# A change to a kernel

A Trainium2 kernel in Tile for eight cores. Each change is traced through the code before it is run; then its result is given, and at the end why.

## The inputs

From the reference program:

~~~python
D_MODEL = 2048
BATCH = 1
SEQ = 256
DEPTH = 1
N_MIXERS = 3
CHUNK = 128
A_WIDTH = D_MODEL
A_HEADS = 8
A_HEAD_DIM = A_WIDTH // A_HEADS
B_WIDTH = D_MODEL
B_GROUPS = 4
B_GROUP_DIM = B_WIDTH // B_GROUPS
POOL_WINDOWS = (2, 4, 8, 16)
C_WIDTH = D_MODEL
CONV_WIDTH = 31
N_EXPERTS = 16
N_GROUPS = 4
EXPERTS_PER_GROUP = N_EXPERTS // N_GROUPS
TOP_K = 2
D_EXPERT = D_MODEL // 2
EXPERT_BLOCK = 128
RMS_EPS = 1e-6
LN_EPS = 1e-5
kernel_name = 'hybrid_gmlp_pool_conformer_grouped_moe'
_drawn_inputs = setup_float32
def setup_float32(seed: int = 0) -> dict:
    key = jax.random.key(0)
    ks = iter(jax.random.split(key, 32))
    nrm = lambda shape, scale: jax.random.normal(next(ks), shape, jnp.float32) * scale
    na, nb, nc = (len(range(m, DEPTH, N_MIXERS)) for m in range(N_MIXERS))
    out_scale = (2.0 * DEPTH) ** -0.5
    return {
        'x': nrm((BATCH, SEQ, D_MODEL), 1.0),
        'norm_mix_g': 1.0 + nrm((DEPTH, D_MODEL), 0.05),
        'norm_ffn_g': 1.0 + nrm((DEPTH, D_MODEL), 0.05),
        'final_g': 1.0 + nrm((D_MODEL,), 0.05),
        'a_w_in': nrm((na, D_MODEL, 2 * A_WIDTH), D_MODEL ** -0.5),
        'a_v_gain': 1.0 + nrm((na, A_WIDTH), 0.05),
        'a_w_s': nrm((na, A_HEADS, CHUNK, CHUNK), 0.5 * CHUNK ** -0.5),
        'a_b_s': 1.0 + nrm((na, A_HEADS, CHUNK), 0.1),
        'a_w_out': nrm((na, A_WIDTH, D_MODEL), A_WIDTH ** -0.5 * out_scale),
        'b_w_in': nrm((nb, D_MODEL, B_WIDTH), D_MODEL ** -0.5),
        'b_w_grp': nrm((nb, B_GROUPS, B_GROUP_DIM, B_GROUP_DIM), B_GROUP_DIM ** -0.5),
        'b_b_grp': nrm((nb, B_GROUPS, B_GROUP_DIM), 0.02),
        'b_scale': 1.0 + nrm((nb, B_WIDTH), 0.1),
        'b_w_out': nrm((nb, B_WIDTH, D_MODEL), B_WIDTH ** -0.5 * out_scale),
        'c_w_in': nrm((nc, D_MODEL, 2 * C_WIDTH), D_MODEL ** -0.5),
        'c_dw_w': nrm((nc, CONV_WIDTH, C_WIDTH), CONV_WIDTH ** -0.5),
        'c_dw_b': nrm((nc, C_WIDTH), 0.02),
        'c_ln_g': 1.0 + nrm((nc, C_WIDTH), 0.05),
        'c_ln_b': nrm((nc, C_WIDTH), 0.02),
        'c_w_out': nrm((nc, C_WIDTH, D_MODEL), C_WIDTH ** -0.5 * out_scale),
        'router_w': nrm((D_MODEL, N_EXPERTS), D_MODEL ** -0.5),
        'router_b': nrm((N_EXPERTS,), 0.01),
        'moe_w_gate': nrm((DEPTH, N_EXPERTS, D_MODEL, D_EXPERT), D_MODEL ** -0.5),
        'moe_w_up': nrm((DEPTH, N_EXPERTS, D_MODEL, D_EXPERT), D_MODEL ** -0.5),
        'moe_w_down': nrm((DEPTH, N_EXPERTS, D_EXPERT, D_MODEL), D_EXPERT ** -0.5 * out_scale),
    }
def setup_float32(seed=0):
    import zlib
    import numpy as np
    out = dict(_drawn_inputs(seed))
    spreads = {}
    factors = {}
    for name, (base, spread) in spreads.items():
        noise = np.random.default_rng([zlib.crc32(name.encode()), seed]).standard_normal(out[name].shape)
        drawn = base * np.exp(spread * noise) if base else spread * noise
        out[name] = __import__('jax').numpy.asarray(drawn.astype(out[name].dtype))
    for name, factor in factors.items():
        out[name] = (out[name] * factor).astype(out[name].dtype)
    return out
def setup_inputs():
    return {k: jnp.asarray(v).astype(jnp.bfloat16) for k, v in setup_float32(0).items()}
~~~

## The kernel

This version passes the check below. Lines that stand in the diff are not repeated here, as marked.

~~~python
import concourse.bass as bass
import concourse.tile as tile
from concourse import mybir
F32 = mybir.dt.float32
BF = mybir.dt.bfloat16
ALU = mybir.AluOpType
ACTF = mybir.ActivationFunctionType
AX = mybir.AxisListType
ALL = ("core_a", "core_b", "hbm")
# ... lines 10 to 15 stand in the diff
        "a_w_s": (None, ALL, None, None),
        "a_b_s": (None, ALL, None),
        "a_v_gain": (None, ALL),
        "router_w": (ALL, None),
        "moe_w_gate": (None, ALL, None, None),
        "moe_w_up": (None, ALL, None, None),
        "moe_w_down": (None, ALL, None, None),
    }
def kernel(tc, ins, outs):
    nc = tc.nc
# ... lines 26 to 31 stand in the diff
            return sb.tile(shape, dt, name=name)
        def big(shape, name):
# ... lines 34 to 89 stand in the diff
            onesf = tl([128, 128], F32, "onesf")
# ... lines 91 to 167 stand in the diff
            wsS = tl([128, 2, 128], BF, "wsS")
# ... lines 169 to 268 stand in the diff
                pg = pst("mm", [128, 2, 2 * W], F32, 4)
                for q in range(2):
# ... lines 271 to 292 stand in the diff
                    pg = pst("mm", [128, 2, W], F32, 4)
                    pu = pst("mm", [128, 2, W], F32, 4)
                    for q in range(2):
                        for pp, nm in ((pg, "g"), (pu, "u")):
# ... lines 297 to 345 stand in the diff
~~~

## The check

Each version is built for the chip and then run in the instruction-level simulator with its race detector on. The run must end, and the outputs must be finite and agree with the reference within bounds. A version can fail by a data race, a semaphore race, a deadlock, NaN or inf, wrong values, a read of memory that it has not written, or a refusal by the build. The simulator fills memory that was never written with NaN and refuses most reads of bytes that still belong to an earlier tile. Tile gives a tile its slot at its first write; tiles of one tag take their slots in the order in which the code first writes them, while other ready work may be reordered; a deadlock over slots is found when the kernel is built.

## Change 1, to the kernel above

~~~diff
--- before.py
+++ after.py
@@ -10,6 +10,7 @@
 GROUPS = [list(range(8))]
 W = 96
 EPS = 1e-6
+BLOCKS = [(0, 512), (512, 512), (1024, 512), (1536, 256), (1792, 256)]
 def input_shard_spec():
     return {
         "a_w_out": (None, None, ALL),
@@ -26,6 +27,7 @@
     V, A, P, T, S = nc.vector, nc.scalar, nc.gpsimd, nc.tensor, nc.sync
     x = ins["x"][0]
     out = outs[0]
+    NB = len(BLOCKS)
     with tc.sbuf_pool(name="sb", bufs=1) as sb, tc.sbuf_pool(name="wr", bufs=15) as wr, \
             tc.psum_pool(name="ps", bufs=1) as ps:
         def tl(shape, dt, name):
@@ -34,56 +36,40 @@
             return wr.tile(shape, BF, name=name, tag="wpiece")
         def pst(tag, shape, dt=F32, bufs=2):
             return ps.tile(shape, dt, name=tag, tag=tag, bufs=bufs)
-        bufs_out = {}
         ssq_all = tl([128, 8, 2], F32, "ssq_all")
         gall = tl([128, 8, 2, 256], BF, "gall")
         rall = tl([128, 8, 34], F32, "rall")
         hall = tl([128, 2, 8, 256], BF, "hall")
-        a2a = [tl([128, 8, 128], BF, f"a2a{j}") for j in range(4)]
-        fall = tl([128, 8, 2, 4, 64], BF, "fall")
-        fssq = tl([128, 8, 2], F32, "fssq")
+        a2a = [tl([128, 8, 2, w // 8], BF, f"a2a{j}") for j, (_, w) in enumerate(BLOCKS)]
+        fall = [tl([128, 8, 2 * (w // 8) + (4 if j == NB - 1 else 0)], BF, f"fall{j}") for j, (_, w) in enumerate(BLOCKS)]
         with tc.collective(
             replica_groups=GROUPS,
-            shared_outs=[ssq_all[:], gall[:], rall[:], hall[:], *[t[:] for t in a2a], fall[:], fssq[:]],
-            sems=10,
+            shared_outs=[ssq_all[:], gall[:], rall[:], hall[:], *[t[:] for t in a2a], *[t[:] for t in fall]],
+            sems=4 + 2 * NB,
         ) as cc:
             sems = list(cc.sems)
             def bcast(dst, src, dst_full, **kw):
                 s = sems.pop()
                 n = cc.remote_dma_broadcast_einops(dst, src, remote_sem=s, **kw)
                 cc.wait_inc(s, n, acquire=[dst_full])
+            A.preload_act_table(ACTF.Gelu_apprx_tanh)
+            cst = tl([36, 128], BF, "cst")
             xt = big([128, 2, 2048], "xt")
-            for c in range(2):
-                S.dma_start(out=xt[:, c, :], in_=x[c * 128:(c + 1) * 128, :])
+            S.dma_start(out=xt[:, 0, :], in_=x[0:128, :])
+            A.dma_start(out=cst[0:16, :], in_=ins["norm_mix_g"][0].rearrange("(k p) -> k p", p=128))
+            S.dma_start(out=xt[:, 1, :], in_=x[128:256, :])
             pid = S.partition_id()
             wv = big([128, 16, 256], "wv")
             wu = big([128, 16, 256], "wu")
             wo = big([128, 16, 256], "wo")
             w_in = ins["a_w_in"][0]
-            S.dma_start(out=wv[:], in_=w_in[:, bass.ds(pid * 256 + 2048, 256)].rearrange("(k p) f -> p k f", p=128))
+            for h in range(2):
+                S.dma_start(out=wv[:, h * 8:h * 8 + 8, :], in_=w_in[h * 1024:(h + 1) * 1024, bass.ds(pid * 256 + 2048, 256)].rearrange("(k p) f -> p k f", p=128))
             S.dma_start(out=wu[:], in_=w_in[:, bass.ds(pid * 256, 256)].rearrange("(k p) f -> p k f", p=128))
             S.dma_start(out=wo[:], in_=ins["a_w_out"][0].rearrange("(k p) f -> p k f", p=128))
             xs = tl([128, 2, 256], BF, "xs")
             S.dma_start(out=xs[:], in_=x[:, bass.ds(pid * 256, 256)].rearrange("(c p) f -> p c f", p=128))
-            gmix = tl([128, 16], BF, "gmix")
-            gffn = tl([128, 16], BF, "gffn")
-            gffn_c = tl([128, 2], BF, "gffn_c")
-            ws = tl([128, 128], BF, "ws")
-            bsb = tl([128, 128], BF, "bsb")
-            gain = tl([128, 2], BF, "gain")
-            rw = tl([128, 2, 16], BF, "rw")
-            rb = tl([128, 16], BF, "rb")
-            gfin = tl([128, 4, 64], BF, "gfin")
-            with nc.allow_non_contiguous_dma(reason="small vectors"):
-                A.dma_start(out=gmix[:], in_=ins["norm_mix_g"][0].rearrange("(k p) -> p k", p=128))
-                A.dma_start(out=ws[:], in_=ins["a_w_s"][0, 0])
-                A.dma_start(out=bsb[:], in_=ins["a_b_s"][0].partition_broadcast(128) if False else ins["a_b_s"][0, 0:1, :].to_broadcast([128, 128]))
-                A.dma_start(out=gain[:], in_=ins["a_v_gain"][0].rearrange("(k p) -> p k", p=128))
-                A.dma_start(out=rw[:], in_=ins["router_w"][:, :].rearrange("(k p) f -> p k f", p=128))
-                A.dma_start(out=rb[:], in_=ins["router_b"][:].unsqueeze(0).to_broadcast([128, 16]))
-                A.dma_start(out=gffn[:], in_=ins["norm_ffn_g"][0].rearrange("(k p) -> p k", p=128))
-                S.dma_start(out=gffn_c[:], in_=ins["norm_ffn_g"][0, bass.ds(pid * 256, 256)].rearrange("(k p) -> p k", p=128))
-                S.dma_start(out=gfin[:], in_=ins["final_g"][:].rearrange("(j s f) -> s j f", j=4, s=8)[bass.ds(pid, 1)].to_broadcast([128, 4, 64]))
+            S.dma_start(out=cst[34:36, :], in_=ins["norm_ffn_g"][0, bass.ds(pid * 256, 256)].rearrange("(k p) -> k p", p=128))
             ident = tl([128, 128], BF, "ident")
             identf = tl([128, 128], F32, "identf")
             ones = tl([128, 128], BF, "ones")
@@ -91,77 +77,126 @@
             ustrict = tl([128, 128], BF, "ustrict")
             tmask = tl([128, 128], F32, "tmask")
             iota = tl([128, 128], F32, "iota")
-            lm4 = tl([128, 4, 4], F32, "lm4")
+            iotar = tl([128, 128], F32, "iotar")
+            ntl4 = tl([128, 4, 4], F32, "ntl4")
             nhalf = tl([128, 2], F32, "nhalf")
-            V.memset(nhalf[:], -0.5)
             V.memset(onesf[:], 1.0)
             V.memset(ones[:], 1.0)
+            V.memset(nhalf[:], -0.5)
+            vpid = V.partition_id()
             P.affine_select(out=identf[:], in_=onesf[:], pattern=[[1, 128]], compare_op=ALU.is_equal, fill=0.0, base=0, channel_multiplier=-1)
             V.tensor_copy(ident[:], identf[:])
+            bsb = tl([128, 128], BF, "bsb")
+            ws = tl([128, 128], BF, "ws")
+            gainb = tl([128, 256], BF, "gainb")
+            rw = tl([128, 2, 16], BF, "rw")
+            rb = tl([128, 16], BF, "rb")
+            gfin = tl([128, 256], BF, "gfin")
+            P.dma_start(out=cst[16:32, :], in_=ins["norm_ffn_g"][0].rearrange("(k p) -> k p", p=128))
+            P.dma_start(out=ws[:], in_=ins["a_w_s"][0, 0])
+            P.dma_start(out=gainb[:], in_=ins["a_v_gain"][0:1, :].to_broadcast([128, 256]))
+            bs1 = tl([1, 128], BF, "bs1")
+            P.dma_start(out=bs1[:], in_=ins["a_b_s"][0, 0:1, :])
+            P.dma_start(out=rw[:], in_=ins["router_w"][:, :].rearrange("(k p) f -> p k f", p=128))
+            P.dma_start(out=rb[:], in_=ins["router_b"][:].unsqueeze(0).to_broadcast([128, 16]))
             P.affine_select(out=tmask[:], in_=onesf[:], pattern=[[1, 128]], compare_op=ALU.is_ge, fill=0.0, base=0, channel_multiplier=-1)
             P.affine_select(out=ustrict[:], in_=ones[:], pattern=[[1, 128]], compare_op=ALU.is_gt, fill=0.0, base=0, channel_multiplier=-1)
-            P.affine_select(out=lm4[:], in_=onesf[:, 0:16].rearrange("p (e j) -> p e j", e=4), pattern=[[1, 4], [-1, 4]], compare_op=ALU.is_gt, fill=0.0, base=0, channel_multiplier=0)
             P.iota(iota[:], pattern=[[1, 128]], base=0, channel_multiplier=0, allow_small_or_imprecise_dtypes=True)
-            rwg = tl([128, 2, 16], F32, "rwg")
-            V.tensor_tensor(out=rwg[:], in0=rw[:], in1=gffn_c[:].unsqueeze(2).to_broadcast([128, 2, 16]), op=ALU.mult)
-            wsT = tl([128, 128], F32, "wsT")
-            tp = pst("tp", [128, 128], BF)
-            T.transpose(tp[:], ws[:], ident[:])
-            V.tensor_tensor(out=wsT[:], in0=tp[:], in1=tmask[:], op=ALU.mult)
-            gate, up, down = ins["moe_w_gate"][0], ins["moe_w_up"][0], ins["moe_w_down"][0]
-            yT = big([128, 16, 256], "yT")
-            y = big([128, 2, 2048], "y")
-            pieces = []
-            tiles = {}
+            P.iota(iotar[:], pattern=[[-1, 128]], base=127, channel_multiplier=0, allow_small_or_imprecise_dtypes=True)
+            V.memset(ntl4[:], 0.0)
+            for e in range(1, 4):
+                V.memset(ntl4[:, e, 0:e], -1e-30)
+            hid = [tl([128, 8, 128], BF, f"hid{e}") for e in range(2)]
             for e in range(2):
-                for b in range(4):
-                    for nm, src in (("g", gate), ("u", up)):
-                        pieces.append(((nm, e, b), src[e, :, b * 256:(b + 1) * 256].rearrange("(k p) f -> p k f", p=128), [128, 16, 256]))
-            for j in range(4):
-                for e in range(2):
-                    pieces.append((("d", e, j), down[e, :, j * 512:(j + 1) * 512].rearrange("(m p) f -> p m f", p=128), [128, 8, 512]))
+                P.memset(hid[e][:], 0.0)
+            gall_t = tl([128, 36], F32, "gvecs")
+            tpg = pst("tp", [128, 16], BF)
+            T.transpose(tpg[:], cst[0:16, :], ident[0:16, 0:16])
+            V.tensor_copy(gall_t[:, 0:16], tpg[:])
+            gmix = gall_t[:, 0:16]
+            gffn = gall_t[:, 16:32]
             def rstd_of(ssum, name, n):
                 var = tl([128, n], F32, name + "_v")
                 r = tl([128, n], F32, name)
                 V.tensor_scalar(out=var[:], in0=ssum, scalar1=1.0 / 2048, scalar2=EPS, op0=ALU.mult, op1=ALU.add)
                 P.tensor_tensor(out=r[:], in0=var[:], in1=nhalf[:, 0:n], op=ALU.pow)
                 return r
+            yT = big([128, 16, 256], "yT")
             ssx = tl([128, 2], F32, "ssx")
             sc0 = tl([128, 2048], BF, "sc0")
-            for c in range(2):
-                A.activation(out=sc0[:], in_=xt[:, c, :], func=ACTF.Square, accum_out=ssx[:, c:c + 1])
-                r = rstd_of(ssx[:, c:c + 1], f"rx{c}", 1)
-                V.tensor_scalar(out=y[:, c, :], in0=xt[:, c, :], scalar1=r[:], scalar2=None, op0=ALU.mult)
+            sc3 = tl([128, 2048], BF, "sc3")
+            for c in range(2):
                 for k4 in range(4):
                     tp = pst("tp", [128, 4, 128], BF)
                     for q in range(4):
                         k = k4 * 4 + q
-                        T.transpose(tp[:, q, :], y[:, c, k * 128:(k + 1) * 128], ident[:])
-                    V.tensor_tensor(out=yT[:, k4 * 4:k4 * 4 + 4, c * 128:(c + 1) * 128], in0=tp[:],
-                                    in1=gmix[:, k4 * 4:k4 * 4 + 4].unsqueeze(2).to_broadcast([128, 4, 128]), op=ALU.mult)
+                        T.transpose(tp[:, q, :], xt[:, c, k * 128:(k + 1) * 128], ident[:])
+                    if k4 % 2 == 0:
+                        V.tensor_tensor(out=yT[:, k4 * 4:k4 * 4 + 4, c * 128:(c + 1) * 128], in0=tp[:],
+                                        in1=gmix[:, k4 * 4:k4 * 4 + 4].unsqueeze(2).to_broadcast([128, 4, 128]), op=ALU.mult)
+                    else:
+                        for q in range(4):
+                            k = k4 * 4 + q
+                            A.activation(out=yT[:, k, c * 128:(c + 1) * 128], in_=tp[:, q, :], func=ACTF.Copy, scale=gmix[:, k:k + 1])
+            A.activation(out=sc0[:], in_=xt[:, 0, :], func=ACTF.Square, accum_out=ssx[:, 0:1])
+            V.scalar_tensor_tensor(out=sc3[:], in0=xt[:, 1, :], scalar=1.0, in1=xt[:, 1, :], op0=ALU.mult, op1=ALU.mult, accum_out=ssx[:, 1:2])
+            rx = rstd_of(ssx[:], "rx", 2)
+            gate, up, down = ins["moe_w_gate"][0], ins["moe_w_up"][0], ins["moe_w_down"][0]
+            tiles = {}
             prev = []
-            for key, src, shp in pieces:
-                t = wr.tile(shp, BF, name="wpiece", tag="wpiece")
-                d = S.dma_start(out=t[:], in_=src)
-                if len(prev) >= 2:
-                    tc.add_manual_dep(d.ins, prev[-2].ins.name, mybir.DependencyInfo(mybir.DependencyClass.Sync, mybir.DependencyReason.DATA), reason="pace")
+            def load(dst, src):
+                d = S.dma_start(out=dst, in_=src)
+                if len(prev) >= 3:
+                    tc.add_manual_dep(d.ins, prev[-3].ins.name, mybir.DependencyInfo(mybir.DependencyClass.Sync, mybir.DependencyReason.DATA), reason="pace")
                 prev.append(d)
-                tiles[key] = t
+            for e in range(2):
+                for b in range(4):
+                    for nm, src in (("g", gate), ("u", up)):
+                        t = big([128, 16, 256], "wpiece")
+                        for h in range(2):
+                            load(t[:, h * 8:h * 8 + 8, :], src[e, h * 1024:(h + 1) * 1024, b * 256:(b + 1) * 256].rearrange("(k p) f -> p k f", p=128))
+                        tiles[(nm, e, b)] = t
+            for j, (c0, w) in enumerate(BLOCKS):
+                for e in range(2):
+                    t = big([128, 8, w], "wpiece")
+                    n = w // 256
+                    for h in range(n):
+                        load(t[:, h * 8 // n:(h + 1) * 8 // n, :], down[e, h * 1024 // n:(h + 1) * 1024 // n, c0:c0 + w].rearrange("(m p) f -> p m f", p=128))
+                    tiles[("d", e, j)] = t
             vg = tl([128, 2, 256], BF, "vg")
+            vgg = tl([128, 2, 256], BF, "vgg")
             ssv = tl([128, 2], F32, "ssv")
             for c in range(2):
                 pv = pst("mm", [128, 512], F32, 4)
                 for k in range(16):
                     T.matmul(pv[:, 0:256], yT[:, k, c * 128:(c + 1) * 128], wv[:, k, :], start=(k == 0), stop=(k == 15))
-                A.activation(out=vg[:, c, :], in_=pv[:, 0:256], func=ACTF.Gelu_apprx_tanh)
-                A.activation(out=sc0[:, 0:256], in_=vg[:, c, :], func=ACTF.Square, accum_out=ssv[:, c:c + 1])
+                A.activation(out=vg[:, c, :], in_=pv[:, 0:256], func=ACTF.Gelu_apprx_tanh, scale=rx[:, c:c + 1])
+                V.scalar_tensor_tensor(out=sc3[:, 0:256], in0=vg[:, c, :], scalar=1.0, in1=vg[:, c, :], op0=ALU.mult, op1=ALU.mult, accum_out=ssv[:, c:c + 1])
             bcast(ssq_all[:], ssv[:], ssq_all[:], repeat="R p f -> S p R f")
+            V.tensor_tensor(out=vgg[:], in0=vg[:], in1=gainb[:].unsqueeze(1).to_broadcast([128, 2, 256]), op=ALU.mult)
+            ub = tl([128, 2, 256], BF, "ub")
             uT = tl([128, 2, 256], BF, "uT")
-            for dt in range(2):
+            for c in range(2):
                 pu = pst("mm", [128, 512], F32, 4)
                 for k in range(16):
-                    T.matmul(pu[:, 0:256], wu[:, k, dt * 128:(dt + 1) * 128], yT[:, k, :], start=(k == 0), stop=(k == 15))
-                A.activation(out=uT[:, dt, :], in_=pu[:, 0:256], func=ACTF.Gelu_apprx_tanh)
+                    T.matmul(pu[:, 0:256], yT[:, k, c * 128:(c + 1) * 128], wu[:, k, :], start=(k == 0), stop=(k == 15))
+                A.activation(out=ub[:, c, :], in_=pu[:, 0:256], func=ACTF.Gelu_apprx_tanh, scale=rx[:, c:c + 1])
+                tp = pst("tp", [128, 2, 128], BF)
+                for dt in range(2):
+                    T.transpose(tp[:, dt, :], ub[:, c, dt * 128:(dt + 1) * 128], ident[:])
+                V.tensor_copy(uT[:, :, c * 128:(c + 1) * 128], tp[:])
+            wsT = tl([128, 128], BF, "wsT")
+            tp = pst("tp", [128, 128], BF)
+            T.transpose(tp[:], ws[:], ident[:])
+            V.tensor_tensor(out=wsT[:], in0=tp[:], in1=tmask[:], op=ALU.mult)
+            tpg = pst("tp", [128, 36], BF)
+            T.transpose(tpg[:], cst[0:36, :], ident[0:36, 0:36])
+            V.tensor_copy(gall_t[:, 16:36], tpg[:, 16:36])
+            rwg = tl([128, 2, 16], F32, "rwg")
+            V.tensor_tensor(out=rwg[:], in0=rw[:], in1=gall_t[:, 34:36].unsqueeze(2).to_broadcast([128, 2, 16]), op=ALU.mult)
+            fg = ins["final_g"]
+            for j, (c0, w) in enumerate(BLOCKS):
+                P.dma_start(out=gfin[:, c0 // 8:(c0 + w) // 8], in_=fg[:].unsqueeze(0)[:, bass.ds(P.partition_id() * (w // 8) + c0, w // 8)].to_broadcast([128, w // 8]))
             sv2 = tl([128, 2], F32, "sv2")
             V.tensor_reduce(out=sv2[:], in_=ssq_all[:].rearrange("p r f -> p f r"), axis=AX.X, op=ALU.add)
             rv = rstd_of(sv2[:], "rv", 2)
@@ -169,100 +204,80 @@
             for c in range(2):
                 V.tensor_scalar(out=wsS[:, c, :], in0=wsT[:], scalar1=rv[:, c:c + 1], scalar2=None, op0=ALU.mult)
             gT = tl([128, 2, 256], BF, "gT")
-            psv = pst("mm", [128, 2, 2, 128], F32, 4)
             for dt in range(2):
+                psv = pst("mm", [128, 2, 128], F32, 4)
                 for c in range(2):
-                    T.matmul(psv[:, dt, c, :], vg[:, c, dt * 128:(dt + 1) * 128], wsS[:, c, :], start=True, stop=True)
-            svt = tl([128, 2, 2, 128], F32, "svt")
-            for dt in range(2):
-                V.scalar_tensor_tensor(out=svt[:, dt], in0=psv[:, dt], scalar=gain[:, dt:dt + 1], in1=bsb[:].unsqueeze(1).to_broadcast([128, 2, 128]), op0=ALU.mult, op1=ALU.add)
-                V.tensor_tensor(out=gT[:, dt, :], in0=svt[:, dt].rearrange("p c t -> p (c t)"), in1=uT[:, dt, :], op=ALU.mult)
+                    T.matmul(psv[:, c, :], ones[0:1, :], bs1[:], start=True, stop=False)
+                    T.matmul(psv[:, c, :], vgg[:, c, dt * 128:(dt + 1) * 128], wsS[:, c, :], start=False, stop=True)
+                V.tensor_tensor(out=gT[:, dt, :], in0=psv[:].rearrange("p c t -> p (c t)"), in1=uT[:, dt, :], op=ALU.mult)
             bcast(gall[:], gT[:], gall[:], repeat="R p d f -> S p R d f")
             hf = tl([128, 2, 256], F32, "hf")
             hb = tl([128, 2, 256], BF, "hb")
             pk = tl([128, 2, 17], F32, "pk")
+            hT = tl([128, 2, 256], F32, "hT")
             for c in range(2):
                 pm = pst("mm", [128, 512], F32, 4)
                 for k in range(16):
                     T.matmul(pm[:, 0:256], gall[:, k // 2, k % 2, c * 128:(c + 1) * 128], wo[:, k, :], start=(k == 0), stop=(k == 15))
                 V.tensor_tensor(out=hf[:, c, :], in0=pm[:, 0:256], in1=xs[:, c, :], op=ALU.add)
+                A.activation(out=sc0[:, 0:256], in_=hf[:, c, :], func=ACTF.Square, accum_out=pk[:, c, 16:17])
                 A.activation(out=hb[:, c, :], in_=hf[:, c, :], func=ACTF.Copy)
-                A.activation(out=sc0[:, 0:256], in_=hf[:, c, :], func=ACTF.Square, accum_out=pk[:, c, 16:17])
-            hT = tl([128, 2, 256], F32, "hT")
+            plg = pst("mm", [128, 2, 16], F32, 4)
             for c in range(2):
                 tpf = pst("mm", [128, 2, 128], F32, 4)
                 for dt in range(2):
                     T.transpose(tpf[:, dt, :], hf[:, c, dt * 128:(dt + 1) * 128], identf[:])
                 V.tensor_copy(hT[:, :, c * 128:(c + 1) * 128], tpf[:])
-            plg = pst("mm", [128, 2, 16], F32, 4)
-            for c in range(2):
                 for dt in range(2):
                     T.matmul(plg[:, c, :], hT[:, dt, c * 128:(c + 1) * 128], rwg[:, dt, :], start=(dt == 0), stop=(dt == 1))
             V.tensor_copy(pk[:, :, 0:16], plg[:])
             bcast(rall[:], pk[:].rearrange("p c f -> p (c f)"), rall[:], repeat="R p f -> S p R f")
             bcast(hall[:], hb[:], hall[:], repeat="R p c f -> S p c R f")
+            A.preload_act_table(ACTF.Exp)
             rs = tl([128, 2, 17], F32, "rs")
             V.tensor_reduce(out=rs[:].rearrange("p c f -> p (c f)"), in_=rall[:].rearrange("p r f -> p f r"), axis=AX.X, op=ALU.add)
             rh = rstd_of(rs[:, :, 16], "rh", 2)
             lg = tl([128, 2, 16], F32, "lg")
-            V.tensor_tensor(out=lg[:], in0=rs[:, :, 0:16], in1=rh[:].unsqueeze(2).to_broadcast([128, 2, 16]), op=ALU.mult)
             mx = tl([128, 2], F32, "mx")
-            V.tensor_reduce(out=mx[:], in_=lg[:], axis=AX.X, op=ALU.max)
-            V.tensor_tensor(out=lg[:], in0=lg[:], in1=mx[:].unsqueeze(2).to_broadcast([128, 2, 16]), op=ALU.subtract)
+            V.tensor_reduce(out=mx[:], in_=rs[:, :, 0:16], axis=AX.X, op=ALU.max)
+            V.tensor_tensor(out=lg[:], in0=rs[:, :, 0:16], in1=mx[:].unsqueeze(2).to_broadcast([128, 2, 16]), op=ALU.subtract)
             ex = tl([128, 2, 16], F32, "ex")
-            A.activation(out=ex[:], in_=lg[:], func=ACTF.Exp)
             se = tl([128, 2], F32, "se")
-            V.tensor_reduce(out=se[:], in_=ex[:], axis=AX.X, op=ALU.add)
-            V.reciprocal(se[:], se[:])
-            pr = tl([128, 2, 16], F32, "pr")
-            V.tensor_tensor(out=pr[:], in0=ex[:], in1=se[:].unsqueeze(2).to_broadcast([128, 2, 16]), op=ALU.mult)
             sel = tl([128, 2, 16], F32, "sel")
-            V.tensor_tensor(out=sel[:], in0=pr[:], in1=rb[:].unsqueeze(1).to_broadcast([128, 2, 16]), op=ALU.add)
+            for c in range(2):
+                A.activation(out=ex[:, c, :], in_=lg[:, c, :], func=ACTF.Exp, scale=rh[:, c:c + 1], accum_out=se[:, c:c + 1])
+                V.scalar_tensor_tensor(out=sel[:, c, :], in0=rb[:], scalar=se[:, c:c + 1], in1=ex[:, c, :], op0=ALU.mult, op1=ALU.add)
+            A.preload_act_table(ACTF.Silu)
             def ranks(v, n, name):
                 gt = tl([128, n, 4, 4], F32, name + "gt")
-                ge = tl([128, n, 4, 4], F32, name + "ge")
                 rk = tl([128, n, 4], F32, name + "rk")
-                vj = v.unsqueeze(2).to_broadcast([128, n, 4, 4])
-                ve = v.unsqueeze(3).to_broadcast([128, n, 4, 4])
-                V.tensor_tensor(out=gt[:], in0=vj, in1=ve, op=ALU.is_gt)
-                V.tensor_tensor(out=ge[:], in0=vj, in1=ve, op=ALU.is_ge)
-                V.tensor_tensor(out=ge[:], in0=ge[:], in1=lm4[:].unsqueeze(1).to_broadcast([128, n, 4, 4]), op=ALU.mult)
-                V.tensor_tensor(out=gt[:], in0=gt[:], in1=ge[:], op=ALU.max)
+                V.tensor_tensor(out=gt[:], in0=v.unsqueeze(2).to_broadcast([128, n, 4, 4]), in1=v.unsqueeze(3).to_broadcast([128, n, 4, 4]), op=ALU.subtract)
+                V.tensor_tensor(out=gt[:], in0=gt[:], in1=ntl4[:].unsqueeze(1).to_broadcast([128, n, 4, 4]), op=ALU.is_gt)
                 V.tensor_reduce(out=rk[:], in_=gt[:], axis=AX.X, op=ALU.add)
                 return rk
             sel4 = sel[:].rearrange("p c (g e) -> p (c g) e", e=4)
             rk = ranks(sel4, 8, "re")
-            m4 = tl([128, 8, 4], F32, "m4")
-            V.tensor_scalar(out=m4[:], in0=rk[:], scalar1=1.5, scalar2=None, op0=ALU.is_lt)
             sm = tl([128, 8, 4], F32, "sm")
-            V.tensor_tensor(out=sm[:], in0=sel4, in1=m4[:], op=ALU.mult)
+            V.scalar_tensor_tensor(out=sm[:], in0=rk[:], scalar=1.5, in1=sel4, op0=ALU.is_lt, op1=ALU.mult)
             gs = tl([128, 2, 4], F32, "gs")
             V.tensor_reduce(out=gs[:].rearrange("p c g -> p (c g)"), in_=sm[:], axis=AX.X, op=ALU.add)
             rg = ranks(gs[:], 2, "rg")
             V.tensor_scalar(out=rg[:], in0=rg[:], scalar1=0.5, scalar2=None, op0=ALU.is_lt)
-            V.tensor_tensor(out=m4[:], in0=m4[:], in1=rg[:].rearrange("p c g -> p (c g)").unsqueeze(2).to_broadcast([128, 8, 4]), op=ALU.mult)
+            m4 = tl([128, 8, 4], BF, "m4")
+            V.scalar_tensor_tensor(out=m4[:], in0=rk[:], scalar=1.5, in1=rg[:].rearrange("p c g -> p (c g)").unsqueeze(2).to_broadcast([128, 8, 4]), op0=ALU.is_lt, op1=ALU.mult)
             m16 = m4[:].rearrange("p (c g) e -> p c (g e)", c=2)
-            V.tensor_tensor(out=pr[:], in0=pr[:], in1=m16, op=ALU.mult)
-            V.tensor_reduce(out=se[:], in_=pr[:], axis=AX.X, op=ALU.add)
-            V.reciprocal(se[:], se[:])
-            V.tensor_tensor(out=pr[:], in0=pr[:], in1=se[:].unsqueeze(2).to_broadcast([128, 2, 16]), op=ALU.mult)
-            vpid = V.partition_id()
-            mo = tl([128, 2, 2], BF, "mo")
-            gw = tl([128, 2, 2], F32, "gw")
-            V.tensor_copy(mo[:], m16[:, :, bass.ds(vpid * 2, 2)])
-            V.tensor_copy(gw[:], pr[:, :, bass.ds(vpid * 2, 2)])
-            prk = pst("mm", [128, 2, 2], F32, 4)
-            T.matmul(prk[:, 0, :], ustrict[:], mo[:, 0, :], start=True, stop=True)
-            T.matmul(prk[:, 1, :], ones[:], mo[:, 0, :], start=True, stop=False)
-            T.matmul(prk[:, 1, :], ustrict[:], mo[:, 1, :], start=False, stop=True)
+            prk = pst("mm", [128, 2, 16], F32, 4)
+            T.matmul(prk[:, 0, :], ustrict[:], m16[:, 0, :], start=True, stop=True)
+            T.matmul(prk[:, 1, :], ones[:], m16[:, 0, :], start=True, stop=False)
+            T.matmul(prk[:, 1, :], ustrict[:], m16[:, 1, :], start=False, stop=True)
             slot = tl([128, 2, 2], F32, "slot")
-            V.tensor_scalar(out=slot[:], in0=mo[:], scalar1=-1000.0, scalar2=1000.0, op0=ALU.mult, op1=ALU.add)
-            V.tensor_tensor(out=slot[:], in0=slot[:], in1=prk[:], op=ALU.add)
-            V.tensor_scalar(out=slot[:, :, 1], in0=slot[:, :, 1], scalar1=-1.0, scalar2=127.0, op0=ALU.mult, op1=ALU.add)
+            V.tensor_scalar(out=slot[:], in0=m16[:, :, bass.ds(vpid * 2, 2)], scalar1=-1000.0, scalar2=1000.0, op0=ALU.mult, op1=ALU.add)
+            V.tensor_tensor(out=slot[:], in0=slot[:], in1=prk[:, :, bass.ds(vpid * 2, 2)], op=ALU.add)
             sab = tl([128, 2, 2, W], BF, "sab")
             for c in range(2):
-                V.tensor_scalar(out=sab[:, c, 0, :], in0=iota[:, 0:W], scalar1=slot[:, c, 0:1], scalar2=rh[:, c:c + 1], op0=ALU.is_equal, op1=ALU.mult)
-                V.tensor_scalar(out=sab[:, c, 1, :], in0=iota[:, 128 - W:128], scalar1=slot[:, c, 1:2], scalar2=rh[:, c:c + 1], op0=ALU.is_equal, op1=ALU.mult)
+                for e in range(2):
+                    src = iota[:, 0:W] if e == 0 else iotar[:, 128 - W:128]
+                    V.tensor_scalar(out=sab[:, c, e, :], in0=src, scalar1=slot[:, c, e:e + 1], scalar2=rh[:, c:c + 1], op0=ALU.is_equal, op1=ALU.mult)
             xT = tl([128, 16, 2, W], BF, "xT")
             hv = hall[:].rearrange("p c r f -> p c (r f)")
             for k2 in range(8):
@@ -271,22 +286,28 @@
                     k = k2 * 2 + q
                     for c in range(2):
                         T.matmul(pg[:, q, :], hv[:, c, k * 128:(k + 1) * 128], sab[:, c].rearrange("p e w -> p (e w)"), start=(c == 0), stop=(c == 1))
-                V.tensor_tensor(out=xT[:, k2 * 2:k2 * 2 + 2].rearrange("p k e w -> p k (e w)"), in0=pg[:],
-                                in1=gffn[:, k2 * 2:k2 * 2 + 2].unsqueeze(2).to_broadcast([128, 2, 2 * W]), op=ALU.mult)
+                if k2 % 2 == 0:
+                    V.tensor_tensor(out=xT[:, k2 * 2:k2 * 2 + 2].rearrange("p k e w -> p k (e w)"), in0=pg[:],
+                                    in1=gffn[:, k2 * 2:k2 * 2 + 2].unsqueeze(2).to_broadcast([128, 2, 2 * W]), op=ALU.mult)
+                else:
+                    for q in range(2):
+                        k = k2 * 2 + q
+                        A.activation(out=xT[:, k].rearrange("p e w -> p (e w)"), in_=pg[:, q, :], func=ACTF.Copy, scale=gffn[:, k:k + 1])
+            ge = tl([128, 2, 16], F32, "ge")
+            gw = tl([128, 2, 2], F32, "gw")
+            sg = tl([128, 2], F32, "sgs")
+            V.tensor_tensor(out=ge[:], in0=ex[:], in1=m16, op=ALU.mult)
+            V.tensor_reduce(out=sg[:], in_=ge[:], axis=AX.X, op=ALU.add)
+            V.reciprocal(sg[:], sg[:])
+            V.tensor_tensor(out=gw[:], in0=ge[:, :, bass.ds(vpid * 2, 2)], in1=sg[:].unsqueeze(2).to_broadcast([128, 2, 2]), op=ALU.mult)
             sc1 = tl([128, 128], F32, "sc1")
             sc2 = tl([128, 128], F32, "sc2")
             scm = tl([128, 2, 128], BF, "scm")
             cm = tl([128, 2, 128], BF, "cm")
             for c in range(2):
                 V.tensor_scalar(out=sc1[:], in0=iota[:], scalar1=slot[:, c, 0:1], scalar2=gw[:, c, 0:1], op0=ALU.is_equal, op1=ALU.mult)
-                V.tensor_scalar(out=sc2[:], in0=iota[:], scalar1=slot[:, c, 1:2], scalar2=gw[:, c, 1:2], op0=ALU.is_equal, op1=ALU.mult)
+                V.tensor_scalar(out=sc2[:], in0=iotar[:], scalar1=slot[:, c, 1:2], scalar2=gw[:, c, 1:2], op0=ALU.is_equal, op1=ALU.mult)
                 V.tensor_tensor(out=scm[:, c, :], in0=sc1[:], in1=sc2[:], op=ALU.add)
-                tp = pst("tp", [128, 128], BF)
-                T.transpose(tp[:], scm[:, c, :], ident[:])
-                V.tensor_copy(cm[:, c, :], tp[:])
-            hid = [tl([128, 8, 128], BF, f"hid{e}") for e in range(2)]
-            for e in range(2):
-                P.memset(hid[e][:], 0.0)
             for e in range(2):
                 lo = 0 if e == 0 else 128 - W
                 for b in range(4):
@@ -297,49 +318,69 @@
                             wt = tiles[(nm, e, b)]
                             for k in range(16):
                                 T.matmul(pp[:, q, :], wt[:, k, q * 128:(q + 1) * 128], xT[:, k, e, :], start=(k == 0), stop=(k == 15))
-                    sg = sb.tile([128, 2, W], F32, name="sg", tag="sg", bufs=2)
-                    A.activation(out=sg[:], in_=pg[:], func=ACTF.Silu)
-                    V.tensor_tensor(out=hid[e][:, b * 2:b * 2 + 2, lo:lo + W], in0=sg[:], in1=pu[:], op=ALU.mult)
-            fin = tl([128, 2, 4, 64], BF, "fin")
-            hfin = tl([128, 4, 2, 64], F32, "hfin")
-            ssf = tl([128, 2, 4], F32, "ssf")
-            for j in range(4):
+                    sgt = sb.tile([128, 2, W], F32, name="sg", tag="sg", bufs=2)
+                    A.activation(out=sgt[:], in_=pg[:], func=ACTF.Silu)
+                    V.tensor_tensor(out=hid[e][:, b * 2:b * 2 + 2, lo:lo + W], in0=sgt[:], in1=pu[:], op=ALU.mult)
+                if e == 0:
+                    for c in range(2):
+                        tp = pst("tp", [128, 128], BF)
+                        T.transpose(tp[:], scm[:, c, :], ident[:])
+                        V.tensor_copy(cm[:, c, :], tp[:])
+            hfin = tl([128, 2, 256], F32, "hfin")
+            ssf = tl([128, 2, NB], F32, "ssf")
+            fin = [tl([128, 2 * (w // 8) + (4 if j == NB - 1 else 0)], BF, f"fin{j}") for j, (_, w) in enumerate(BLOCKS)]
+            def down_block(j):
+                c0, w = BLOCKS[j]
                 py = pst("mm", [128, 512], F32, 4)
                 n = 0
                 for e in range(2):
                     for m in range(8):
-                        T.matmul(py[:], hid[e][:, m, :], tiles[("d", e, j)][:, m, :], start=(n == 0), stop=(n == 15))
+                        T.matmul(py[:, 0:w], hid[e][:, m, :], tiles[("d", e, j)][:, m, :], start=(n == 0), stop=(n == 15))
                         n += 1
                 yb = sb.tile([128, 512], BF, name="yb", tag="yb", bufs=2)
-                A.activation(out=yb[:], in_=py[:], func=ACTF.Copy)
-                ob = sb.tile([128, 8, 2, 64], BF, name="ob", tag="ob", bufs=4)
+                A.activation(out=yb[:, 0:w], in_=py[:, 0:w], func=ACTF.Copy)
+                ob = sb.tile([128, 8, 2, 64], BF, name="ob", tag="ob", bufs=3)
+                obv = ob[:].rearrange("p s c f -> p (s c f)")[:, 0:2 * w].rearrange("p (s c f) -> p s c f", s=8, c=2)
                 for c in range(2):
-                    po = pst("mm", [128, 512], F32, 4)
-                    T.matmul(po[:], cm[:, c, :], yb[:], start=True, stop=True)
+                    po = pst("po", [128, 512], F32, 2)
+                    T.matmul(po[:, 0:w], cm[:, c, :], yb[:, 0:w], start=True, stop=True)
                     if c == 0:
-                        V.tensor_copy(ob[:, :, c, :], po[:].rearrange("p (s f) -> p s f", s=8))
+                        V.tensor_copy(obv[:, :, c, :], po[:, 0:w].rearrange("p (s f) -> p s f", s=8))
                     else:
-                        A.activation(out=ob[:, :, c, :], in_=po[:].rearrange("p (s f) -> p s f", s=8), func=ACTF.Copy)
-                bcast(a2a[j][:], ob[:].rearrange("p s c f -> p s (c f)"), a2a[j][:], rearrange="R p S f -> S p R f")
-                pr2 = pst("mm", [128, 2, 64], F32, 4)
+                        A.activation(out=obv[:, :, c, :], in_=po[:, 0:w].rearrange("p (s f) -> p s f", s=8), func=ACTF.Copy)
+                bcast(a2a[j][:].rearrange("p r c f -> p r (c f)"), obv.rearrange("p s c f -> p s (c f)"), a2a[j][:], rearrange="R p S f -> S p R f")
+            def sum_block(j):
+                c0, w = BLOCKS[j]
+                f = w // 8
+                pr2 = pst("tp", [128, 2, f], F32)
                 for r in range(8):
-                    T.matmul(pr2[:].rearrange("p c f -> p (c f)"), ident[:], a2a[j][:, r, :], start=(r == 0), stop=(r == 7))
-                V.tensor_tensor(out=hfin[:, j], in0=pr2[:], in1=hv[:, :, bass.ds(vpid * 64 + j * 512, 64)], op=ALU.add)
+                    T.matmul(pr2[:].rearrange("p c f -> p (c f)"), ident[:], a2a[j][:, r].rearrange("p c f -> p (c f)"), start=(r == 0), stop=(r == 7))
+                hfj = hfin[:, :, c0 // 8:c0 // 8 + f]
+                V.tensor_tensor(out=hfj, in0=pr2[:], in1=hv[:, :, bass.ds(vpid * f + c0, f)], op=ALU.add)
                 for c in range(2):
-                    V.scalar_tensor_tensor(out=sc1[:, 0:64], in0=hfin[:, j, c, :], scalar=1.0, in1=hfin[:, j, c, :], op0=ALU.mult, op1=ALU.mult, accum_out=ssf[:, c, j:j + 1])
-                V.tensor_tensor(out=fin[:, :, j, :], in0=hfin[:, j], in1=gfin[:, j, :].unsqueeze(1).to_broadcast([128, 2, 64]), op=ALU.mult)
-            ssl = tl([128, 2], F32, "ssl")
-            V.tensor_reduce(out=ssl[:], in_=ssf[:], axis=AX.X, op=ALU.add)
-            bcast(fssq[:], ssl[:], fssq[:], repeat="R p f -> S p R f")
-            bcast(fall[:].rearrange("p r c j f -> p r (c j f)"), fin[:].rearrange("p c j f -> p (c j f)"), fall[:], repeat="R p f -> S p R f")
+                    V.scalar_tensor_tensor(out=sc1[:, 0:f], in0=hfj[:, c, :], scalar=1.0, in1=hfj[:, c, :], op0=ALU.mult, op1=ALU.mult, accum_out=ssf[:, c, j:j + 1])
+                V.tensor_tensor(out=fin[j][:, 0:2 * f].rearrange("p (c f) -> p c f", c=2), in0=hfj, in1=gfin[:, c0 // 8:c0 // 8 + f].unsqueeze(1).to_broadcast([128, 2, f]), op=ALU.mult)
+                if j == NB - 1:
+                    V.tensor_reduce(out=fin[j][:, 2 * f:2 * f + 4].bitcast(F32), in_=ssf[:], axis=AX.X, op=ALU.add)
+                bcast(fall[j][:], fin[j][:], fall[j][:], repeat="R p f -> S p R f")
+            for j in range(NB):
+                down_block(j)
+                if j >= 1:
+                    sum_block(j - 1)
+            sum_block(NB - 1)
             sf2 = tl([128, 2], F32, "sf2")
-            V.tensor_reduce(out=sf2[:], in_=fssq[:].rearrange("p r f -> p f r"), axis=AX.X, op=ALU.add)
+            fl = fall[NB - 1]
+            fN = 2 * (BLOCKS[NB - 1][1] // 8)
+            V.tensor_reduce(out=sf2[:], in_=fl[:, :, fN:fN + 4].bitcast(F32).rearrange("p r f -> p f r"), axis=AX.X, op=ALU.add)
             rf = rstd_of(sf2[:], "rf", 2)
-            o = big([128, 2, 4, 8, 64], "o")
-            for c in range(2):
-                for j in range(4):
-                    if j < 2:
-                        V.tensor_scalar(out=o[:, c, j], in0=fall[:, :, c, j, :], scalar1=rf[:, c:c + 1], scalar2=None, op0=ALU.mult)
+            o = [big([128, 2048], f"o{c}") for c in range(2)]
+            for c in range(2):
+                for j, (c0, w) in enumerate(BLOCKS):
+                    f = w // 8
+                    dst = o[c][:, c0:c0 + w].rearrange("p (r f) -> p r f", r=8)
+                    src = fall[j][:, :, c * f:(c + 1) * f]
+                    if j in (0, 2):
+                        A.activation(out=dst, in_=src, func=ACTF.Copy, scale=rf[:, c:c + 1])
                     else:
-                        A.activation(out=o[:, c, j], in_=fall[:, :, c, j, :], func=ACTF.Copy, scale=rf[:, c:c + 1])
-                S.dma_start(out=out[0, c * 128:(c + 1) * 128, :], in_=o[:, c].rearrange("p j r f -> p (j r f)"))
+                        V.tensor_scalar(out=dst, in0=src, scalar1=rf[:, c:c + 1], scalar2=None, op0=ALU.mult)
+                S.dma_start(out=out[0, c * 128:(c + 1) * 128, :], in_=o[c][:])
~~~

### Trace

1. The diff hunk by hunk, without judgement.
- Header: `BLOCKS` has five column blocks (512, 512, 512, 256, 256), and `NB` is 5.
- Setup: `a2a` and `fall` become one tile per block and `fssq` goes. Semaphores become `4 + 2 * NB`. `cst` of `[36, 128]` replaces several small vectors, and `wv` is loaded in halves.
- Constants: `iotar`, `ntl4`, `gainb`, `bs1` and `gall_t` are new, and `hid` is cleared earlier.
- Mixer: raw `xt` is transposed, `rx` becomes a scale of the Gelu, and `u` is transposed through `ub`. A second `tpg` transposes `cst[0:36, :]`.
- Gate: the bias enters by a K=1 matmul.
- Router: the softmax is left unnormalised, ranks use a difference, and `prk` covers all 16 experts.
- Tail: `down_block` and `sum_block` are staggered, a `po` PSUM tag appears, `ssf` travels inside the last `fin`, and there are two `o` tiles.

2. Semaphores. `sems=4 + 2 * NB` gives 14. The `bcast` calls are ssq, gall, rall and hall, then five for `a2a` and five for `fall`, which is 14. Each call does `s = sems.pop()`, so none is shared.

3. PSUM banks. `tp` has 2 by default, `mm` has 4 and `po` has 2, which is exactly 8. The largest tile, `[128, 512]` in F32, is 2 KiB. `pr2` now uses `tp` with at most 2·64·4 = 512 bytes. The space fits.

4. Weight slots. The tag has 15 slots. First writes run xt, wv, wu, wo, yT, then 16 gate and up pieces, 10 down pieces and two `o` tiles. Pieces 1 to 10 fill slots 6 to 15. Piece 11 needs the slot of `xt`, whose last readers are the transposes and squares, and these depend on none of the later pieces. Piece 12 needs `wv`, freed by the first matmuls. Piece 15 needs `wo`, freed after the gather of `gall`; pieces 13 and 14 take the slots of `wu` and `yT`. That chain reads `cst`, `ws`, `wu` and `xs`, all issued ahead of the pieces or on another queue. The pacing edge runs from a load to one three earlier, so it points backwards only. No cycle appears.

5. SBUF growth. New tiles are `sc3` at 4 KiB, `vgg` and `ub` at 1 KiB each, and a few at 0.5 KiB. `svt` leaves (2 KiB), and `ob` goes from 4 to 3 buffers (2 KiB). Growth is small.

6. Who writes `cst`? Three DMAs do:
- `A.dma_start(out=cst[0:16, :], ...)` writes rows 0 to 15.
- `P.dma_start(out=cst[16:32, :], ...)` writes rows 16 to 31.
- `S.dma_start(out=cst[34:36, :], ...)` writes rows 34 and 35; its source is 256 elements as 2 rows of 128.

The shape is `tl([36, 128], BF, "cst")`. Rows 32 and 33 have no writer among these.

7. Does any other line write rows 32 and 33? The memsets cover `nhalf`, `onesf`, `ones`, `ntl4` and `hid`. The value gain, two rows of 128, goes to `gainb` by broadcast instead. All lines around these stand in the diff, so no hidden write is left for `cst`.

8. Does anything read those rows? The first transpose is `T.transpose(tpg[:], cst[0:16, :], ident[0:16, 0:16])`, which reads written rows only. The second is `T.transpose(tpg[:], cst[0:36, :], ident[0:36, 0:36])`. Its operand takes partitions 0 to 35, so 32 and 33 are read before any write. By the check's own rule those bytes are NaN.

9. Can the NaN be harmless because columns 32 and 33 of the result are unused? The later reads are `gmix` at 0:16, `gffn` at 16:32 and 34:36 for `rwg`, so those two columns are indeed unused. However, the Trainium skill's page "TensorE: Matmul & The Clock Gate" describes a transpose as a matmul with the identity, `out = in.T @ identity`. In a plain sum, 0 times NaN would spread to every column; in a pass-through, two columns remain NaN. Either way `V.tensor_copy(gall_t[:, 16:36], tpg[:, 16:36])` copies columns 32 and 33 on. The transpose has already read unwritten memory, on every schedule.

10. The gate bias. `T.matmul(psv[:, c, :], ones[0:1, :], bs1[:], start=True, stop=False)` has K=1 and gives `bs1[t]` on every partition; the second matmul adds. For c=1 the start clears the bank's bits, but the c=0 group is complete and its data stay. The PSUM page says only bits are cleared. The same holds for `prk` and `plg`.

11. Ranks. With e=2, `ntl4[:, 2, 0:2]` is -1e-30. An equal score at lower j gives 0 > -1e-30, which counts; at higher j, 0 > 0 does not. The tie rule matches the old `lm4`. Leaving the softmax unnormalised scales all scores by `se`, and `rb` is scaled by `se` too, so the order is kept.

12. Slots. For e=1 the old value was 127 - slot compared with `iota`. Now slot is compared with `iotar`, which is 127 - i. These agree, including `iotar[:, 128 - W:128]`.

13. Tail. For j=0, f=64: `obv` is the whole `ob`. For j=3, f=32: it is the first 512 elements, as (8, 2, 32). Both c halves are written before the broadcast. `hv` is read at `vpid * f + c0`, and `gfin` is loaded from the same offset. For j=4, `fin[4]` is 68 wide; columns 64:68 hold two F32 at byte 128, which is aligned. `ssf` columns 0 to 4 are written by then. `fall[4]` rows are 136 bytes, so the bitcast stays aligned.

14. Forecast. Semaphores, banks, slots, gate, router and tail close. The certain fault, met midway through the mixer, is the transpose of `cst[0:36, :]` over rows 32 and 33 that nothing writes. It should stop as a read of unwritten memory. NaN on the way is the second reading, and a pass remains possible only if the transpose moves the NaN into unused columns and nothing objects.

Verdict before the run: it reads memory that it has not written, or goes out of bounds (chance of passing: 14 in 100).

### Result

The version produced NaN or inf.

~~~text
concourse.bass_interp.WorkerFailure: Worker process crashed during simulation: 1 (exit code 1), 2 (exit code 1), 3 (exit code 1), 4 (exit code 1), 5 (exit code 1), 6 (exit code 1), 7 (exit code 1), 8 (exit code 1)
Worker 1 raised bass_rust.NonfiniteError: tp_422 has 256 nan elements, 10%
(The other workers' errors are in this exception's `raised`, and on stderr.)
~~~

## Trying a fix

Steps 6 to 9 found this fault. In `tp_422`, 256 NaN elements are two columns of 128; 10% fits the 2560 elements of `tpg[:, 16:36]`, so likely the copy reported rows 32 and 33. Those rows need a finite write before the transpose.

~~~diff
--- before.py
+++ after.py
@@ -55,4 +55,5 @@
             A.preload_act_table(ACTF.Gelu_apprx_tanh)
             cst = tl([36, 128], BF, "cst")
+            V.memset(cst[32:34, :], 0.0)
             xt = big([128, 2, 2048], "xt")
             S.dma_start(out=xt[:, 0, :], in_=x[0:128, :])
~~~

The memset and the three DMAs now cover all 36 rows without overlap, so every element of `tpg[:, 16:36]` is finite. It starts at partition 32 and adds no tile, semaphore or slot. The remaining risk is a fault behind this stop: the tail now reuses the three `ob` buffers over five broadcasts, and the router and column blocks have not been run to the end. The walk of those parts found nothing wrong, so a pass is likely. Chance of passing: 86 in 100.

The patched version produced NaN or inf.

~~~text
concourse.bass_interp.WorkerFailure: Worker process crashed during simulation: 1 (exit code 1), 3 (exit code 1), 4 (exit code 1)
Worker 1 raised bass_rust.NonfiniteError: fin4_1211 has 1 nan elements, 0.011488970588235293%
(The other workers' errors are in this exception's `raised`, and on stderr.)
~~~

### A second try, on top of the first

The first fault is gone: `tp_422` no longer appears, and the run reaches the tail, where another fault that it hid now shows. `fin4` has 128 · 68 = 8704 BF elements, and 1 of 8704 is the printed 0.011488970588235293%. Its columns 64:68 hold two F32 sums of squares, written through `bitcast(F32)`. The broadcast added by the change then likely reads the whole tile as BF. The low 16 bits of a sound F32 are arbitrary and can spell a BF NaN; 256 such halves per core make that common, and here workers 1, 3 and 4 stopped. A repair can send these words as F32. The packed BF pairs stay finite in that view, since the upper element supplies the exponent. Declaring both `fin` and `fall` as F32 keeps one broadcast and types both ends alike.

~~~diff
--- before.py
+++ after.py
@@ -42,5 +42,5 @@
         hall = tl([128, 2, 8, 256], BF, "hall")
         a2a = [tl([128, 8, 2, w // 8], BF, f"a2a{j}") for j, (_, w) in enumerate(BLOCKS)]
-        fall = [tl([128, 8, 2 * (w // 8) + (4 if j == NB - 1 else 0)], BF, f"fall{j}") for j, (_, w) in enumerate(BLOCKS)]
+        fall = [tl([128, 8, w // 8 + (2 if j == NB - 1 else 0)], F32, f"fall{j}") for j, (_, w) in enumerate(BLOCKS)]
         with tc.collective(
             replica_groups=GROUPS,
@@ -330,5 +330,5 @@
             hfin = tl([128, 2, 256], F32, "hfin")
             ssf = tl([128, 2, NB], F32, "ssf")
-            fin = [tl([128, 2 * (w // 8) + (4 if j == NB - 1 else 0)], BF, f"fin{j}") for j, (_, w) in enumerate(BLOCKS)]
+            fin = [tl([128, w // 8 + (2 if j == NB - 1 else 0)], F32, f"fin{j}") for j, (_, w) in enumerate(BLOCKS)]
             def down_block(j):
                 c0, w = BLOCKS[j]
@@ -361,7 +361,7 @@
                 for c in range(2):
                     V.scalar_tensor_tensor(out=sc1[:, 0:f], in0=hfj[:, c, :], scalar=1.0, in1=hfj[:, c, :], op0=ALU.mult, op1=ALU.mult, accum_out=ssf[:, c, j:j + 1])
-                V.tensor_tensor(out=fin[j][:, 0:2 * f].rearrange("p (c f) -> p c f", c=2), in0=hfj, in1=gfin[:, c0 // 8:c0 // 8 + f].unsqueeze(1).to_broadcast([128, 2, f]), op=ALU.mult)
+                V.tensor_tensor(out=fin[j][:, 0:f].bitcast(BF).rearrange("p (c f) -> p c f", c=2), in0=hfj, in1=gfin[:, c0 // 8:c0 // 8 + f].unsqueeze(1).to_broadcast([128, 2, f]), op=ALU.mult)
                 if j == NB - 1:
-                    V.tensor_reduce(out=fin[j][:, 2 * f:2 * f + 4].bitcast(F32), in_=ssf[:], axis=AX.X, op=ALU.add)
+                    V.tensor_reduce(out=fin[j][:, f:f + 2], in_=ssf[:], axis=AX.X, op=ALU.add)
                 bcast(fall[j][:], fin[j][:], fall[j][:], repeat="R p f -> S p R f")
             for j in range(NB):
@@ -372,6 +372,6 @@
             sf2 = tl([128, 2], F32, "sf2")
             fl = fall[NB - 1]
-            fN = 2 * (BLOCKS[NB - 1][1] // 8)
-            V.tensor_reduce(out=sf2[:], in_=fl[:, :, fN:fN + 4].bitcast(F32).rearrange("p r f -> p f r"), axis=AX.X, op=ALU.add)
+            fN = BLOCKS[NB - 1][1] // 8
+            V.tensor_reduce(out=sf2[:], in_=fl[:, :, fN:fN + 2].rearrange("p r f -> p f r"), axis=AX.X, op=ALU.add)
             rf = rstd_of(sf2[:], "rf", 2)
             o = [big([128, 2048], f"o{c}") for c in range(2)]
@@ -380,5 +380,5 @@
                     f = w // 8
                     dst = o[c][:, c0:c0 + w].rearrange("p (r f) -> p r f", r=8)
-                    src = fall[j][:, :, c * f:(c + 1) * f]
+                    src = fall[j][:, :, c * f // 2:(c + 1) * f // 2].bitcast(BF)
                     if j in (0, 2):
                         A.activation(out=dst, in_=src, func=ACTF.Copy, scale=rf[:, c:c + 1])
~~~

Each broadcast row keeps its bytes: 128, 64, or 136 in the last block. The sums now travel as F32, and every packed pair of finite BF values is finite as F32. Offsets c·f/2 are whole for f of 64 and 32. No tile, semaphore or space is added. The new risk is the bitcast from F32 to BF on sliced views, a direction the kernel did not use before; a wrong value in the output is the lesser risk. Chance of passing: 86 in 100.

The patched version passed the check.

The pass confirms that both stops are gone. The patched version was not run on a chip. The memset defines rows 32 and 33. Retyping `fin` and `fall` sends the same bytes in the same rows, so that hunk only quiets the check, and gives up nothing of the change. A separate F32 tile and broadcast for the sums would also do. The second try gives the row sizes as "128, 64, or 136" bytes, but the first two are counts of BF elements: the rows are 256 bytes for a block of 512 columns, 128 for one of 256, and 136 in the last block, the same before and after the patch.

## Why change 1 failed

For the first fault, the rule that decides is the check's own: memory that was never written holds NaN. Before the change each small vector had a tile of its own, filled whole by its DMA, so no operand covered rows without a writer. The two columns are copied into `gall_t`, but no later line uses them, so in this run it is the checker that objects. What a chip would do with whatever bytes those rows held is not shown here.

The second rule concerns the type under which bytes are read. The low half of an F32 value is no BF number, and a NaN seen there in the BF view says nothing about the sum. The rule rests on the floating-point formats and on the two runs, which differ only in how the tiles are typed and viewed. Before the change the sums travelled in `fssq`, an F32 tile with its own broadcast, and `fall` carried only true BF values. The sums themselves were sound, and a plain copy would have delivered them unchanged.

The trace in hindsight. The forecast was right about the first fault; steps 6 to 9 decided it, by listing the three writers of `cst`, finding rows 32 and 33 bare and following them through the transpose and the copy.

Step 14 is false in "It should stop as a read of unwritten memory": the run stopped on `NonfiniteError`. Step 9 left open whether NaN spreads "to every column" or stays in two. The 10% settles it for the simulator: two columns of the 20 read. Step 14's condition for a pass half came true: the NaN did land in unused columns, but the checker objected.

Step 14 also counts the tail among the parts that "close", and the second run stopped there. Step 13 tested the alignment of the two F32 sums in `fin[4]`, which holds, but did not ask under which type the broadcast reads them. The patched version passed with the rest of the tail as it was.

To carry over. When several small vectors are packed into one tile by separate DMAs, list the rows each writes against the rows that any later instruction reads: here the gap failed the check as soon as a copy read the transpose's output columns, although no later line uses their values. When values of two types share a tile, ask also under which type each later transfer reads them: alignment alone does not keep the low half of an F32 from looking like a BF NaN.
